# A change to a kernel

A Trainium2 kernel in raw Bass. Each change is traced through the code before it is run; then its result is given, and at the end why.

## The inputs

From the reference program:

~~~python
D_MODEL = 2048
BATCH = 1
SEQ = 256
DEPTH = 1
DEC_BATCH = 8
DEC_SEQ = 4
PAST_LEN = 2048
PAGE_SIZE = 128
RW_HEAD = 64
RW_WIDTH = D_MODEL // 2
RW_HEADS = RW_WIDTH // RW_HEAD
RW_DECAY_RANK = 64
RW_ICLR_RANK = 64
RW_COLS = 3 * RW_WIDTH + RW_DECAY_RANK + RW_ICLR_RANK
RW_SPLITS = (RW_WIDTH, 2 * RW_WIDTH, 3 * RW_WIDTH, 3 * RW_WIDTH + RW_DECAY_RANK)
GN_EPS = 64e-5
ML_HEADS = 4
ML_V_WIDTH = D_MODEL // 2
ML_QK_WIDTH = ML_V_WIDTH // 2
ML_DV = ML_V_WIDTH // ML_HEADS
ML_DQK = ML_QK_WIDTH // ML_HEADS
ML_CHUNK = 64
ML_COLS = 2 * ML_QK_WIDTH + 2 * ML_V_WIDTH + 2 * ML_HEADS
ML_SPLITS = (ML_QK_WIDTH, 2 * ML_QK_WIDTH, 2 * ML_QK_WIDTH + ML_V_WIDTH,
             2 * ML_QK_WIDTH + 2 * ML_V_WIDTH, 2 * ML_QK_WIDTH + 2 * ML_V_WIDTH + ML_HEADS)
POOL_WIDTH = D_MODEL // 2
POOL_WINDOWS = (2, 4, 8, 16)
POOL_GROUPS = len(POOL_WINDOWS)
POOL_GW = POOL_WIDTH // POOL_GROUPS
POOL_BUF = max(POOL_WINDOWS) - 1
N_BRANCH = 3
GATE_COLS = N_BRANCH * D_MODEL
~~~

The reference program's inputs, by name, type and shape:

~~~text
x_prompt: float32 [1, 256, 2048]
x_sample: float32 [8, 4, 2048]
cache_mem_k: float32 [1, 8, 256, 4, 128]
cache_mem_v: float32 [1, 8, 256, 4, 128]
state_rwkv_s: float32 [1, 8, 16, 64, 64]
state_rwkv_shift: float32 [1, 8, 3200]
state_mlstm_c: float32 [1, 8, 4, 128, 256]
state_mlstm_n: float32 [1, 8, 4, 128]
state_mlstm_m: float32 [1, 8, 4]
state_pool: float32 [1, 8, 15, 1024]
mem_prompt: float32 [1, 256, 2048]
g_mix: float32 [1, 2048]
w_in: float32 [1, 2048, 13448]
rw_mu: float32 [1, 3200]
rw_w0: float32 [1, 1024]
rw_w2: float32 [1, 64, 1024]
rw_a0: float32 [1, 1024]
rw_a2: float32 [1, 64, 1024]
rw_k_k: float32 [1, 1024]
rw_k_a: float32 [1, 1024]
rw_r_k: float32 [1, 1024]
rw_gn_w: float32 [1, 1024]
rw_gn_b: float32 [1, 1024]
ml_b_i: float32 [1, 4]
ml_b_f: float32 [1, 4]
ml_gn_w: float32 [1, 1024]
pool_w: float32 [1, 4, 256, 256]
pool_scale: float32 [1, 1024]
w_up_rwkv: float32 [1, 1024, 2048]
w_up_mlstm: float32 [1, 1024, 2048]
w_up_pool: float32 [1, 1024, 2048]
w_out: float32 [1, 2048, 2048]
g_xa: float32 [1, 2048]
g_mem: float32 [1, 2048]
xa_wq: float32 [1, 2048, 512]
xa_wk: float32 [1, 2048, 512]
xa_wv: float32 [1, 2048, 512]
xa_wo: float32 [1, 512, 2048]
g_moe: float32 [1, 2048]
moe_wr1: float32 [1, 2048, 4]
moe_br1: float32 [1, 4]
moe_wr2: float32 [1, 2048, 32]
moe_br2: float32 [1, 32]
moe_wg: float32 [1, 32, 2048, 256]
moe_wu: float32 [1, 32, 2048, 256]
moe_wd: float32 [1, 32, 256, 2048]
g_final: float32 [2048]
~~~

## The kernel

This version passes the check below. Parts that the changes do not touch are left out, as marked.

~~~python
from contextlib import ExitStack
import numpy as np
import concourse.bass as bass
from concourse import mybir
F32 = mybir.dt.float32
F32R = mybir.dt.float32r
ALU = mybir.AluOpType
ACT = mybir.ActivationFunctionType
AX = mybir.AxisListType
P = 128
D = 2048
KD = D // P
NPR = 256
NB, NL = 8, 4
NSM = NB * NL
T = NPR + NSM
HALF = D // 2
KH = HALF // P
RWT = 25
XW = 1 + NPR + NB * (1 + NL)
MLH, DQK, DV = 4, 128, 256
BUF = 15
PW = BUF + NPR + NB * (BUF + NL)
# ... lines 24 to 28 left out
FRONT = 11792
# ... lines 30 to 35 left out
def constants():
# ... lines 37 to 39 left out
    c["ident"] = (s == t)
# ... lines 41 to 46 left out
    c["ones_dv"] = np.full((P, P), 1.0 / DV)
    same = (s // NL == t // NL)[:, :NSM] & (s < NSM)
# ... lines 49 to 51 left out
    c["of_seq"] = ((s % NSM) // NL == np.arange(NB)[None, :])
    col = np.arange(T)
    first_ml = (col == 0) | ((col >= NPR) & ((col - NPR) % NL == 0))
# ... lines 55 to 57 left out
    c["head_row"] = (s == (np.arange(MLH * P) // P)[None, :])
# ... lines 59 to 61 left out
    at, o = {}, 0
    for n, a in c.items():
        at[n] = (o, o + a.shape[1])
        o += a.shape[1]
    return np.concatenate([a.astype(np.float32) for a in c.values()], 1), at
CONST, CONST_AT = constants()
# ... lines 68 to 76 left out
        self.sem = ctx.enter_context(nc.semaphore(name))
# ... lines 78 to 83 left out
    def at(self, step, i=0):
        return (i + self.lap) * self.n + self.place[step]
    def done(self, ins, step):
        assert self.steps[self.next % self.n] == step, (step, self.steps[self.next % self.n])
        self.next += 1
        ins.then_inc(self.sem, 1)
# ... lines 90 to 95 left out
def program(nc, A, O):
    with ExitStack() as ctx:
        at = {}
# ... lines 99 to 103 left out
        def placed(name, shape, over, words=0):
            return nc.alloc_sbuf_tensor_at(name, shape, F32, offset=at[over] + 4 * words)
        def sem(name, c=ctx):
            return c.enter_context(nc.semaphore(name))
        const = sb("const", [P, CONST.shape[1]])
        param = sb("param", [P, NPARAM])
        ring = sb("ring", [P, 4, SLOT])
        xn = sb("xn", [P, KD, T])
        mrg = sb("mrg", [P, KD, T])
        ps = ctx.enter_context(nc.psum_tensor("ps", [P, 8, 512], F32))
        def K(name, rows=P, a=0, b=None, base=0):
            lo, hi = CONST_AT[name]
            return const[base:base + rows, lo + a:(hi if b is None else lo + b)]
# ... lines 117 to 124 left out
        with ExitStack() as mix:
# ... lines 126 to 128 left out
            with ExitStack() as c:
                front = sb("front", [P, FRONT], c)
                stage_front(nc, ctx, A, O, locals())
            stage_rwkv(nc, ctx, A, O, locals())
            work = sb("work", [P, WORK], mix)
            cross = cross_places(locals())
            stage_merge(nc, ctx, A, O, locals())
            stage_cross(nc, ctx, A, O, locals())
        stage_moe(nc, ctx, A, O, locals())
# ... lines 138 to 140 left out
def stage_front(nc, ctx0, A, O, env):
    ring, xn, mrg, ps, const, param, K, par, rwx, o_ml, o_pool, rounded, placed = (
        env[k] for k in "ring xn mrg ps const param K par rwx o_ml o_pool rounded placed".split())
    with ExitStack() as ctx:
        sem = lambda n: ctx.enter_context(nc.semaphore(n))
        H = range(MLH)
        SUM_AFTER, SLOTS = 4, 3
        x_h, x_l = rounded("x_high", [P, KD, T], "xn"), rounded("x_rest", [P, KD, T], "mrg")
        raw, w_rest = placed("w_raw", [P, SLOTS, KD, P], "ring"), rounded("w_rest", [P, SLOTS, KD, P], "ring")
        high = rounded("w_high", [P, 2, KD, P], "ring", 6144)
        cst = placed("cst", [P, 2, NB, DV], "ring", 10240)
        poolx = placed("poolx", [P, KH, PW], "ring", 10240)
# ... lines 153 to 160 stand in the diff
        vt = placed("vt", [P, 3, 1024], "front", 4608)
        past_in = placed("past_in", [P, NPAST], "front", 4608)
        win = [placed(f"win{i}", [P, 2, PW], "front", 5792 + 848 * i) for i in range(2)]
        row = lambda j: placed(f"row{j}", [4, T], "front", 7680 + T * j)
        ig, fx, ln, lf, bcum, g, M, m, emt = (row(j)[:, :] for j in range(9))
        wprev, ws = ln, fx
        mean = [placed(f"mean{h}", [P, T], "front", 7680 + T * j) for h, j in enumerate((0, 5, 1, 6))]
        sq = placed("sq", [P, 2, T], "front", 7680 + T * 3)
        sout = placed("sout", [P, RWT, 9], "front", 7680 + T * 8)
        rstd = placed("rstd", [P, T], "front", 10272)
        square, dn = placed("square", [P, T], "front", 10560), placed("dn", [P, T], "front", 10560)
        gt, nout = placed("gt", [P, 24], "front", 10848), placed("nout", [P, MLH, 9], "front", 10872)
        small = placed("small", [P, 42], "front", 10912)
        expo, wts = placed("expo", [P, 416], "front", 10960), placed("wts", [P, 416], "front", 11376)
        gif = placed("gif", [8, T], "front", 10960)
        pout = placed("pout", [P, KH, 9, BUF], "o_ml")
        n_in = small[:, 0:32].rearrange("p (h b) -> p h b", h=MLH)
        b_i, b_f, m_prev = small[0:4, 32:33], small[0:4, 33:34], small[0:4, 34:42]
        seq = lambda a: a[:, NPR:T].rearrange("p (b l) -> p b l", l=NL)
        bl = lambda a: a.rearrange("p (b l) -> p b l", l=NL)
        loaded, past, constants_in, small_in, pool_w = (sem(f"f_{n}") for n in "loaded past const small poolw".split())
        x_in = [sem(f"f_x{n}") for n in range(4)]
        slot = [sem(f"f_slot{s}") for s in range(SLOTS)]
        squares, rooted, summed, variance, inverse = (sem(f"f_{n}") for n in "squares rooted summed var inverse".split())
        x_high, x_rest, w_high, w_low, high_used, tile_done, evac, carried = (
# ... lines 186 to 192 stand in the diff
        pe_steps, dve_steps, act_steps, pool_steps = ["fg", "gt"] + heads("pool") + turned, [], [], []
        dve_steps = ["fx", "ig", "mn", "lf", "bcum", "g", "gmax", "M", "m", "wd", "wl"]
        act_steps = ["abs", "exp", "ln", "emt", "wprev", "ws", "gt"] + heads("pool") + turned
# ... lines 196 to 205 stand in the diff
        a = Steps(ctx, nc, "f_act", act_steps)
        g_ = Steps(ctx, nc, "f_pool", pool_steps + ["pout", "ktm0", "ktm1", "gain", "y0", "o0", "ktm2", "y1", "o1", "ktm3", "y2", "o2", "y3"])
        def bank(t):
            return t if t < POOL_TILES else (2, 6)[t % 2]
# ... lines 210 to 212 left out
        def outputs(t):
            if t < LORA:
                return [(poolx[:, t, BUF:PS0], 0, NPR, False),
                        (poolx[:, t, PS0:PW].rearrange("p (b r) -> p b r", b=NB)[:, :, BUF:BUF + NL], NPR, T, True)]
            if t == GIF:
                return [(gif[:, :], 0, T, False)]
            if t == LORA or t >= RW0:
                to = rwx[:, RWT - 1 if t == LORA else t - RW0, :]
                return [(to[:, 1:1 + NPR], 0, NPR, False),
                        (to[:, 1 + NPR:XW].rearrange("p (b l) -> p b l", b=NB)[:, :, 1:1 + NL], NPR, T, True)]
            return [(mlu[:, t - Q0 if t < O0 else t - O0 + 8, :], 0, T, False)]
        def finish(tt, h):
            o = o_ml[:, 2 * h:2 * h + 2, :]
            return tt(o, o, mean[h][:, :].unsqueeze(1).to_broadcast([P, 2, T]), ALU.mult)
        block = ctx.enter_context(nc.Block())
        @block.sync
        def _(sp):
# ... lines 230 to 234 left out
            def state_in(h):
                if h >= 2:
                    sp.wait_ge(c_out[h % 2], 16)
                else:
                    sp.wait_ge(g_.sem, g_.at("pout"))
# ... lines 240 to 246 stand in the diff
            for n in range(4):
                sp.dma_start(x[:, 4 * n:4 * n + 4, :], A["xT"][:, 4 * n:4 * n + 4, :]).then_inc(x_in[n], 16)
            for t in range(SLOTS):
                weights(t)
            sp.dma_start(const[:, :], A["const"][:, :]).then_inc(constants_in, 16)
# ... lines 252 to 254 left out
            for t in range(SLOTS, TILES):
                next_weights(t)
                if t == V0 + 7:
                    sp.wait_ge(g_.sem, g_.at("pout"))
                    sp.dma_start(O["pool"][:, :, :, :], pout[:, :, :, :]).then_inc(pool_out, 16)
                    state_in(0)
                    state_in(1)
                for h in H[:-1]:
                    if t == O0 + 8 * h + 10:
                        state_out(h)
                    if t == O0 + 8 * h + 11 and h + 2 < MLH:
                        state_in(h + 2)
            sp.wait_ge(v.sem, v.at("m"))
            sp.dma_start(O["ml_m"][:, :], m).then_inc(stored, 16)
            state_out(MLH - 1)
            sp.wait_ge(v.sem, v.at(f"n{MLH - 1}"))
            sp.dma_start(O["ml_n"][:, :, :], nout[:, :, :]).then_inc(stored, 16)
            sp.wait_ge(tile_done, TILES)
            sp.dma_start(ring[:, 1, :], A["w_gate"][1, 0, :, :]).then_inc(env["first_gate"], 16)
            sp.wait_ge(v.sem, v.at("sout"))
            sp.dma_start(O["shift"][:, :, :], sout[:, :, :]).then_inc(stored, 16)
            sp.wait_ge(stored, 48)
# ... lines 277 to 283 stand in the diff
            def tile(t):
                pe.wait_ge(w_high, t + 1)
                if t >= POOL_TILES:
                    pe.wait_ge(evac, t - 1 if t >= POOL_TILES + 2 else bank(t) + 1)
                o = ps[:, bank(t), 0:T]
# ... lines 289 to 310 left out
            def turn_values(e):
# ... lines 312 to 314 left out
                for c in range(3):
                    n = P if c < 2 else NSM
                    b = (0, 1, 3, 4, 5, 7)[3 * e + c]
                    for j in range(4):
                        ins = nc.tensor.transpose(ps[0:n, b, j * P:(j + 1) * P], mlu[:, 8 + 4 * e + j, c * P:c * P + n], ident)
                    q.done(ins, f"vt{c}{e}")
            def scores(h):
                qh, kh = mlu[:, h, :], mlu[:, 4 + h, :]
                if h:
                    pe.wait_ge(v.sem, v.at(f"n{h - 1}"))
                    pe.wait_ge(a.sem, a.at(f"cp{h - 1}"))
# ... lines 326 to 332 left out
                sel = const[0:4, CONST_AT["head_row"][0] + h * P:CONST_AT["head_row"][0] + (h + 1) * P]
# ... lines 334 to 336 left out
                for c in range(3):
                    n = P if c < 2 else NSM
                    ins = nc.tensor.transpose(ps[0:n, 7, c * P:(c + 1) * P], kh[:, c * P:c * P + n], ident)
                q.done(ins, f"k{h}")
            def numerators(h):
# ... lines 342 to 363 stand in the diff
                for o, r0, r1 in ((ps[:, 7, 0:DV], vt[:, 0, h * DV:(h + 1) * DV], vt[:, 1, h * DV:(h + 1) * DV]),
                                  (ps[:, 7, DV:DV + 1], K("ones")[:, 0:1], K("ones")[:, 0:1])):
                    mm(o, kt[:, 0, :], r0, start=True, stop=False)
                    mm(o, kt[:, 1, :], r1, start=False, stop=True)
                q.done(mm(ps[:, 7, DV + 1:DV + 1 + NB], kt[0:NSM, 2, :], K("of_seq", NSM), start=True, stop=True), f"u{h}")
            def decode_state(h, part):
# ... lines 370 to 374 left out
                for j in range(4):
                    b = j + 4 * (part == "B")
                    ins = mm(ps[:, 4 + j // 2, j % 2 * DV:(j % 2 + 1) * DV], ktm[:, b, :], vt[0:NSM, 2, h * DV:(h + 1) * DV],
                             start=True, stop=True)
                q.done(ins, f"d{part}{h}")
            def mean_square(h):
                pe.wait_ge(a.sem, a.at(f"sq{h}"))
                pe.wait_ge(v.sem, v.at(f"w{min(h + 1, MLH - 1)}"))
                if h:
                    pe.wait_ge(v.sem, v.at(f"v{h - 1}"))
                for e in range(2):
                    ins = mm(ps[:, 0, 0:T], K("ones_dv"), sq[:, e, :], start=(e == 0), stop=(e == 1))
# ... lines 387 to 390 left out
            for t in range(O0):
# ... lines 392 to 398 left out
                if t == GIF + 3:
                    pe.wait_ge(evac, GIF + 1)
                    q.done(mm(ps[0:4, 0, 0:T], const[0:8, CONST_AT["ident"][0] + 4:CONST_AT["ident"][0] + 8], gif[:, :],
                              start=True, stop=True), "fg")
                if t == GIF + 9:
                    pe.wait_ge(a.sem, a.at("ws"))
                    for c in range(3):
                        n = P if c < 2 else NSM
                        for i, r in enumerate((g, ws)):
                            ins = nc.tensor.transpose(ps[0:n, 7, c * 8 + 4 * i:c * 8 + 4 * i + 4], r[:, c * P:c * P + n],
                                                      K("ident", 4, 0, 4))
# ... lines 410 to 415 left out
            for h in H:
# ... lines 417 to 427 left out
                if h == MLH - 1:
# ... lines 429 to 431 left out
        def _(act):
            fn = nc.scalar.activation
            def split(t):
# ... lines 435 to 440 left out
                fn(high[:, t % 2, :, :], raw[:, t % SLOTS, :, :], ACT.Copy).then_inc(w_high, 1)
            def gates():
                act.wait_ge(v.sem, v.at("fx"))
                a.done(fn(ln, fx, ACT.Abs), "abs")
                act.wait_ge(a.sem, a.at("abs"))
# ... lines 446 to 455 left out
            def values(e):
                for c in range(3):
# ... lines 458 to 460 left out
                    a.done(fn(vt[0:n, c, e * 512:(e + 1) * 512], ps[0:n, b, :], ACT.Copy), f"vt{c}{e}")
            def square_of(h):
# ... lines 463 to 465 left out
                a.done(fn(sq[:, :, :], o_ml[:, 2 * h:2 * h + 2, :], ACT.Square), f"sq{h}")
            def root_of(h):
                act.wait_ge(v.sem, v.at(f"v{h}"))
                a.done(fn(mean[h][:, :], mean[h][:, :], ACT.Sqrt), f"root{h}")
# ... lines 470 to 473 left out
            for k in range(KD):
                if k % 4 == 0:
                    act.wait_ge(x_in[k // 4], 16)
                fn(x_h[:, k, :], x[:, k, :], ACT.Copy, scale=par("g_mix", k)).then_inc(x_high, 1)
            for t in range(-1, O0):
# ... lines 479 to 486 left out
                if t == GIF + 10:
                    act.wait_ge(q.sem, q.at("gt"))
                    fn(gt[:, 0:16], ps[:, 7, 0:16], ACT.Copy)
                    a.done(fn(gt[0:NSM, 16:24], ps[0:NSM, 7, 16:24], ACT.Copy), "gt")
                if GIF + 11 <= t < GIF + 15:
                    h = t - GIF - 11
                    act.wait_ge(q.sem, q.at(f"pool{h}"))
                    for e in range(2):
                        ins = fn(o_pool[:, 2 * h + e, :], ps[:, 4 + e, 0:T], ACT.Copy, scale=par("pool_scale", 2 * h + e))
# ... lines 496 to 499 left out
            for h in H:
                act.wait_ge(q.sem, q.at(f"b{h}"))
                if h >= 2:
                    act.wait_ge(v.sem, v.at(f"cB{h - 2}"))
                a.done(fn(wps[h % 2][:, :], ps[:, 3, T:T + NSM], ACT.Copy), f"wp{h}")
                act.wait_ge(v.sem, v.at(f"x{h}"))
# ... lines 506 to 520 stand in the diff
                    a.done(fn(mlu[:, 8:16, :], mlu[:, 8:16, :], ACT.Sigmoid), "sig")
                splits(h, 3)
                if h:
                    root_of(h - 1)
                if h == MLH - 1:
                    square_of(h)
                splits(h, 4)
                if h == MLH - 1:
                    root_of(h)
        @block.vector
        def _(dve):
# ... lines 532 to 535 left out
            def evacuate(t):
# ... lines 537 to 540 left out
                for o, lo, hi, by_seq in outputs(t):
                    n = 8 if t == GIF else P
                    src, by = ps[0:n, bank(t), lo:hi], rstd[0:n, lo:hi]
                    if by_seq:
                        src, by = bl(src), bl(by)
# ... lines 546 to 557 left out
            def gate_rows():
# ... lines 559 to 576 left out
                v.done(tt(seq(wprev), m_prev.unsqueeze(2).to_broadcast([4, NB, NL]), seq(M), ALU.subtract), "wd")
                ts(ws[:, 0:NPR], g[:, 0:NPR], M[:, NPR - 1:NPR], None, ALU.subtract)
                v.done(tt(seq(ws), seq(g), seq(M)[:, :, NL - 1:NL].to_broadcast([4, NB, NL]), ALU.subtract), "wl")
            def distances(h):
                gp = lambda c, n=P: gt[0:n, 8 * c + h:8 * c + h + 1]
                dve.wait_ge(q.sem, q.at(f"b{h}"))
                ts(expo[:, 0:NPR], ps[:, 1, 0:NPR], gp(0), 0.0, ALU.subtract, ALU.max)
                ts(expo[:, NPR:384], ps[:, 1, P:NPR], gp(1), 0.0, ALU.subtract, ALU.max)
# ... lines 585 to 593 stand in the diff
                v.done(tt(wts[0:NSM, 384:416], ps[0:NSM, 0, 384:416], expo[0:NSM, 384:416], ALU.mult), f"w{h}")
                dve.wait_ge(v.sem, v.at(f"w{h}"))
                for c in range(2):
                    tt(wts[:, c * NPR:c * NPR + P], wts[:, c * NPR:c * NPR + P], K("lt_le")[:, P:2 * P], ALU.mult)
                v.done(tt(wts[0:NSM, 384:416], wts[0:NSM, 384:416], K("seq_lt_le", NSM)[:, NSM:2 * NSM], ALU.mult), f"wm{h}")
# ... lines 599 to 605 left out
            def outcome(h):
                dve.wait_ge(a.sem, a.at(f"abs{h}"))
# ... lines 608 to 615 left out
            def last_of_seq(h):
                return bl(wps[h % 2][:, :])[:, :, NL - 1]
            def normaliser(h):
                dve.wait_ge(a.sem, a.at(f"cp{h}"))
                nc.vector.tensor_copy(nout[:, h, 0:1], ps[:, 7, DV:DV + 1])
                tt(nout[:, h, 1:9], n_in[:, h, :], last_of_seq(h), ALU.mult).then_inc(scanned, 1)
                dve.wait_ge(scanned, 2 + h)
                v.done(tt(nout[:, h, 1:9], nout[:, h, 1:9], ps[:, 7, DV + 1:DV + 1 + NB], ALU.add), f"n{h}")
            def state(h, part):
                dve.wait_ge(q.sem, q.at(f"d{part}{h}"))
                for j in range(4):
                    b = j + 4 * (part == "B")
                    ins = stt(out=cst[:, h % 2, b, :], in0=cst[:, h % 2, b, :], scalar=wps[h % 2][:, NL * b + NL - 1:NL * b + NL],
                              in1=ps[:, 4 + j // 2, j % 2 * DV:(j % 2 + 1) * DV], op0=ALU.mult, op1=ALU.add)
# ... lines 630 to 633 left out
            def inverse_of(h):
                dve.wait_ge(a.sem, a.at(f"root{h}"))
# ... lines 636 to 658 left out
            for h in H:
# ... lines 660 to 677 left out
                if h == MLH - 1:
                    variance_of(h)
                step(t + 7)
            inverse_of(MLH - 1)
            evacuate(TILES - 1)
            tt(xn[:, 0:JOIN, :], x_h[:, 0:JOIN, :], x_l[:, 0:JOIN, :], ALU.add).then_inc(joined, 1)
            dve.wait_ge(g_.sem, g_.at(f"y{MLH - 1}"))
            dve.wait_ge(v.sem, v.at(f"rs{MLH - 1}"))
            v.done(finish(tt, MLH - 1), "o3")
            dve.wait_ge(joined, 1)
            tt(xn[:, 0:JOIN, :], xn[:, 0:JOIN, :], rstd[:, :].unsqueeze(1).to_broadcast([P, JOIN, T]), ALU.mult)
# ... lines 689 to 691 left out
        def _(pool):
# ... lines 693 to 715 left out
            for h in H:
# ... lines 717 to 730 left out
                for k in range(2):
                    ins = ts(d[:, k, NPR:T].rearrange("p (b l) -> p b l", b=NB),
                             src[:, k, PS0:PW].rearrange("p (b r) -> p b r", b=NB)[:, :, BUF:BUF + NL], 1.0 / w, None, ALU.mult)
# ... lines 734 to 736 left out
                g_.done(tt(d[:, :, 0:16], src[:, :, BUF:BUF + 16], inv.unsqueeze(1).to_broadcast([P, 2, 16]), ALU.mult), f"first{h}")
# ... lines 738 to 740 left out
                for k in range(2):
                    dd = d[:, k, NPR:T].rearrange("p (b l) -> p b l", b=NB)
                    ins = tt(dd, dd, x_[:, k, PS0:PW].rearrange("p (b r) -> p b r", b=NB)[:, :, BUF:BUF + NL], ALU.subtract)
                g_.done(ins, f"d{h}")
            for k in range(KH):
                nc.gpsimd.tensor_copy(pout[:, k, 0, :], poolx[:, k, PS0 - BUF:PS0])
# ... lines 747 to 752 stand in the diff
                    pool.wait_ge(q.sem, q.at(f"dB{h - 1}"))
                g_.done(tt(ktm[:, :, :], kt[0:NSM, 2, :].unsqueeze(1).to_broadcast([NSM, NB, P]),
                           K("of_seq", NSM).unsqueeze(2).to_broadcast([NSM, NB, P]), ALU.mult), f"ktm{h}")
            def gated(h):
                pool.wait_ge(a.sem, a.at(f"sq{h}"))
                o = o_ml[:, 2 * h:2 * h + 2, :]
                g_.done(tt(o, o, mlu[:, 8 + 2 * h:10 + 2 * h, :], ALU.mult), f"y{h}")
# ... lines 760 to 765 left out
            pool.wait_ge(a.sem, a.at("sig"))
            for k in range(KH):
                ins = ts(mlu[:, 8 + k, :], mlu[:, 8 + k, :], par("ml_gn", k), None, ALU.mult)
            g_.done(ins, "gain")
            pool.wait_ge(g_.sem, g_.at("gain"))
            for h in H[:-1]:
                gated(h)
                finished(h)
                if h + 2 < MLH:
                    by_sequence(h + 2)
            gated(MLH - 1)
# ... lines 777 to 779 left out
            tt(xn[:, JOIN:KD, :], xn[:, JOIN:KD, :], rstd[:, :].unsqueeze(1).to_broadcast([P, KD - JOIN, T]), ALU.mult)
def stage_rwkv(nc, ctx0, A, O, env):
    ring, xn, mrg, ps, const, param, K, par, rwx, o_ml, o_pool = (
        env[k] for k in "ring xn mrg ps const param K par rwx o_ml o_pool".split())
    with ExitStack() as ctx:
        sem = lambda n: ctx.enter_context(nc.semaphore(n))
        sb = lambda n, s: ctx.enter_context(nc.sbuf_tensor(n, s, F32))
# ... lines 787 to 813 left out
        seq = lambda x: x[:, NPR:T].rearrange("p (b l) -> p b l", l=NL)
# ... lines 815 to 818 left out
        pe_steps = ["G00", "z", "a", "ss", "U00", "G01", "U01", "tr0", "tr1", "tr2"]
        pe_steps += [f"bk{x}{h}" for x in H for h in H] + ["sk0", "sk1", "w0", "w1"]
        fill_after = {1: "G10", 2: "U10", 5: "U11"}
        for l in LV:
            pe_steps += [f"z{l}"] + ([] if l == 0 else [f"t{l}", f"u{l}"] if l < 6 else [f"u{l}"])
            if l in fill_after:
                pe_steps += [fill_after[l]]
            if l < 2:
                pe_steps += [f"sz{l}"] + ([f"su{l}"] if l else [])
        pe_steps += ["g0", "gs", "sa0", "sas", "y0", "ys", "s0", "g1", "sa1", "y1", "s1", "ds", "G11", "mean", "bonus", "var"]
        q = Steps(ctx, nc, "w_pe", pe_steps)
# ... lines 830 to 842 left out
        act_steps = ["kksq", "tz", "ta", "root", "G00", "ek", "er", "ekap", "ec", "G01", "tr0", "tr1", "tr2"]
        for l in LV:
            act_steps += ([f"z{l}"] if l else []) + (["sz1"] if l == 1 else [])
            if l == 1:
                act_steps += ["G10"]
        act_steps += ["g0", "gs", "sa0", "sas", "g1", "sa1", "ys", "G11", "sq", "groot"]
        a = Steps(ctx, nc, "w_act", act_steps)
# ... lines 850 to 864 left out
        def _(sp):
# ... lines 866 to 882 left out
            def store(i):
                sp.wait_ge(v.sem, v.at("s1", i))
                settled(sp)
                sp.dma_start(tile(O["rw_p"], i), st1[:, :]).then_inc(stp_out, 16)
                sp.wait_ge(v.sem, v.at("dsp", i))
                settled(sp)
                sp.dma_start(O["rw_s"][bass.ds(i, 1), :, :, :].rearrange("o p b v -> (o p) b v"), sts[:, :, :]).then_inc(st_out, 16)
# ... lines 890 to 907 left out
        def _(pe):
            mm, ident = nc.tensor.matmul, K("ident")
            pe.sem_inc(q.sem, q.n)
            w = [ring[:, s, :].rearrange("p (k n) -> p k n", k=KD) for s in (1, 0, 2)]
            with pe.Fori(0, N) as i:
# ... lines 913 to 948 left out
                for c in range(3):
                    n = P if c < 2 else NSM
                    for j, src in enumerate((v_, kb[:, 0, :], kb[:, 1, :])):
                        ins = nc.tensor.transpose(ps[0:n, (5, 6, 2)[c], j * P:(j + 1) * P], src[:, c * P:c * P + n], ident)
# ... lines 953 to 980 left out
                for l in LV:
# ... lines 982 to 985 left out
                    for j in range(4):
                        ins = mm(ps[:, 6, j * P:(j + 1) * P], xm[:, l % 2, j, :], ident if l == 0 else tm[:, j, :],
                                 start=True, stop=True)
                    q.done(ins, f"z{l}")
                    if l == 0:
# ... lines 991 to 993 left out
                        for h in H:
                            ins = mm(ps[0:NSM, 4, h * NSM:(h + 1) * NSM], sxm[:, 0, h, :], K("ident", NSM)[:, 0:NSM], start=True, stop=True)
# ... lines 996 to 1032 left out
                for h in H:
                    o = ps[0:NSM, 4, P + 64 * h:P + 64 * h + 64]
                    mm(o, sk[:, h, 0, 0, :], vt(2, h, NSM), start=True, stop=False)
                    ins = mm(o, K("ident", NSM)[:, 0:NSM], s0t[0:NSM, h, :], start=False, stop=True)
# ... lines 1037 to 1056 left out
                for h in H:
                    o = ps[hs(h), 3, NPR:T]
                    ins = mm(o, s0t[NSM:64, h, :], const[NSM:64, CONST_AT["ident"][0] + NSM:CONST_AT["ident"][0] + 64],
# ... lines 1060 to 1102 left out
                pe.wait_ge(a.sem, a.at("sq", i))
                q.done(mm(ps[:, 2, 0:T], K("heads_mean"), csm, start=True, stop=True), "var")
        @block.scalar
        def _(act):
# ... lines 1107 to 1110 left out
            with act.Fori(0, N) as i:
# ... lines 1112 to 1118 left out
                a.done(fn(ek, ek, ACT.Sqrt), "root")
# ... lines 1120 to 1130 left out
                for c in range(3):
                    n = P if c < 2 else NSM
                    act.wait_ge(q.sem, q.at(f"tr{c}", i))
                    a.done(fn(tok[0:n, c, :], ps[0:n, (5, 6, 2)[c], 0:3 * P], ACT.Copy), f"tr{c}")
                for l in range(1, 7):
                    act.wait_ge(q.sem, q.at(f"z{l}", i))
                    act.wait_ge(q.sem, q.at(f"u{l - 1}", i)) if l > 1 else act.wait_ge(v.sem, v.at("w1", i))
                    a.done(fn(zm, ps[:, 6, :].rearrange("p (j t) -> p j t", j=4), ACT.Copy), f"z{l}")
                    if l == 1:
                        act.wait_ge(q.sem, q.at("sz1", i))
                        a.done(fn(sz[:, :, :], ps[0:NSM, 4, 0:64].rearrange("p (h t) -> p h t", h=2), ACT.Copy), "sz1")
# ... lines 1142 to 1146 left out
                a.done(fn(rhs[:, 0, :], ps[:, 4, 0:P], ACT.Copy), "g0")
                act.wait_ge(q.sem, q.at("gs", i))
                a.done(fn(rhs[0:NSM, 2, :], ps[0:NSM, 4, P:2 * P], ACT.Copy), "gs")
                act.wait_ge(q.sem, q.at("sas", i))
                a.done(fn(nsa[:, 0, :], ps[:, 5, 0:P], ACT.Copy, scale=-1.0), "sa0")
                act.wait_ge(q.sem, q.at("sas", i))
                a.done(fn(nsa[0:NSM, 2, :], ps[0:NSM, 5, P:2 * P], ACT.Copy, scale=-1.0), "sas")
                act.wait_ge(q.sem, q.at("g1", i))
                fn(rhs[:, 1, 0:64], ps[:, 4, 0:64], ACT.Copy)
                a.done(fn(rhs[:, 1, 64:128], ps[:, 5, 0:64], ACT.Copy), "g1")
                act.wait_ge(q.sem, q.at("sa1", i))
                a.done(fn(nsa[:, 1, :], ps[:, 4, P:2 * P], ACT.Copy, scale=-1.0), "sa1")
                act.wait_ge(q.sem, q.at("y1", i))
                act.wait_ge(v.sem, v.at("dsp", i))
                fn(er[:, NPR:T], ps[:, 3, NPR:T], ACT.Copy)
                a.done(fn(sg, ps[:, 6, 0:T], ACT.Copy), "ys")
# ... lines 1163 to 1166 left out
                a.done(fn(csm, ekap, ACT.Square), "sq")
# ... lines 1168 to 1170 left out
        def _(dve):
            ts, tt, stt = nc.vector.tensor_scalar, nc.vector.tensor_tensor, nc.vector.scalar_tensor_tensor
            dxs = dx[:, NPR + 1:XW].rearrange("p (b l) -> p b l", b=NB)[:, :, 0:NL]
            now = lambda x: x[:, 1 + NPR:XW].rearrange("p (b l) -> p b l", b=NB)[:, :, 1:1 + NL]
# ... lines 1175 to 1191 left out
            with dve.Fori(0, N) as i:
# ... lines 1193 to 1215 left out
                WA("root")
# ... lines 1217 to 1242 left out
                for x in H:
                    for h in H:
                        WQ(f"bk{x}{h}")
                        out = (kkm, bbm)[x][:, h, :, :, :].rearrange("p c x t -> p c (x t)")
                        v.done(tt(out, ps[:, 3 + 2 * x + h, :].rearrange("p (c n) -> p c n", c=2),
                                  K("lt_le").unsqueeze(1).to_broadcast([P, 2, 256]), ALU.mult), f"bk{x}{h}")
                for h in H:
                    WQ(f"sk{h}")
                    v.done(tt(sk[:, h, :, :, :].rearrange("p x y t -> p x (y t)"),
                              ps[0:NSM, 2 + h, 0:128].rearrange("p (x n) -> p x n", x=2),
                              K("seq_lt_le", NSM).unsqueeze(1).to_broadcast([NSM, 2, 64]), ALU.mult), f"sk{h}")
                for h in H:
# ... lines 1255 to 1257 left out
                    v.done(tt(wtmp.rearrange("p (b n) -> p b n", b=NB), ps[0:64, 4 + h, :].rearrange("p (b n) -> p b n", b=NB),
                              K("of_seq", 64).unsqueeze(2).to_broadcast([64, NB, 64]), ALU.mult), f"wm{h}")
# ... lines 1260 to 1263 left out
                for l in LV:
                    if l == 0:
                        one4 = K("ident").unsqueeze(1).to_broadcast([P, 4, P])
                        one2 = K("ident", NSM)[:, 0:NSM].unsqueeze(1).to_broadcast([NSM, 2, NSM])
# ... lines 1268 to 1303 left out
                v.done(tt(sts[:, :, :], sts[:, :, :], seq(er)[:, :, NL - 1:NL].to_broadcast([P, NB, 64]), ALU.mult), "dsp")
# ... lines 1305 to 1321 left out
        def _(pool):
            tt = nc.gpsimd.tensor_tensor
            pool.sem_inc(g_.sem, g_.n)
            def spread(out, src):
                return tt(out, src.unsqueeze(1).to_broadcast([NSM, NB, P]),
                          K("of_seq", NSM).unsqueeze(2).to_broadcast([NSM, NB, P]), ALU.mult)
            with pool.Fori(0, N) as i:
                bb = bbm[:, :, :, 0, :].rearrange("p h c t -> p (h c) t")
                for l in LV:
# ... lines 1331 to 1336 left out
                    g_.done(tt(xm[:, l % 2, :, :], bb, K(f"level{LEVELS[l]}").unsqueeze(1).to_broadcast([P, 4, P]), ALU.mult), f"x{l}")
                    if l < 2:
                        if l == 0:
                            pool.wait_ge(v.sem, v.at("sk1", i))
                        g_.done(tt(sxm[:, l, :, :], sk[:, :, 1, 0, :],
                                   K(f"seq_level{LEVELS[l]}", NSM).unsqueeze(1).to_broadcast([NSM, 2, NSM]), ALU.mult), f"sx{l}")
# ... lines 1343 to 1354 left out
class Norm:
    def __init__(self, nc, ctx, name, src, out, gain, bank, width, tmp):
        self.nc, self.src, self.out, self.gain, self.bank, self.width = nc, src, out, gain, bank, width
        self.sq, self.rstd = tmp[:, 0:2, 0:width], tmp[:, 2, 0:width]
# ... lines 1359 to 1361 left out
        self.mean, self.rooted = new("mean"), new("root")
        self.inverse = new("inverse")
        self.done = new("done")
    def act(self, act, ready=None):
        for k in range(KD):
# ... lines 1367 to 1370 left out
            self.nc.scalar.activation(self.sq[:, k % 2, :], self.src[:, k, :], ACT.Square).then_inc(self.squared, 1)
        act.wait_ge(self.mean, 1)
        self.nc.scalar.activation(self.rstd, self.rstd, ACT.Sqrt).then_inc(self.rooted, 1)
    def pe(self, pe, ps, ones):
        for k in range(KD):
            pe.wait_ge(self.squared, k + 1)
            self.nc.tensor.matmul(ps[:, self.bank, 0:self.width], ones, self.sq[:, k % 2, :], start=(k == 0),
# ... lines 1378 to 1388 left out
def of_own_seq(x):
    return x.rearrange("p (b n) -> p b n", n=NSM + NL)[:, :, 0:NL]
def cross_places(env):
    placed, rounded = env["placed"], env["rounded"]
# ... lines 1393 to 1397 left out
def stage_merge(nc, ctx0, A, O, env):
    ring, xn, mrg, ps, const, K, par, rwx, rounded, placed = (
        env[k] for k in "ring xn mrg ps const K par rwx rounded placed".split())
# ... lines 1401 to 1405 left out
    with ExitStack() as ctx:
        sem = lambda n: ctx.enter_context(nc.semaphore(n))
# ... lines 1408 to 1458 left out
        def _(sp):
# ... lines 1460 to 1488 left out
            sp.dma_start(O["mk"][:, :, :], mkt[:, :, :]).then_inc(caches["kv_out"], 16)
            sp.wait_ge(mv_out, 2)
            sp.dma_start(O["mv"][:, :, :], mv[:, :, :]).then_inc(caches["kv_out"], 16)
        @block.tensor
        def _(pe):
            mm, ident = nc.tensor.matmul, K("ident")
# ... lines 1495 to 1519 left out
            for j in range(TILES):
# ... lines 1521 to 1537 left out
                if j == KD + 2 * XH:
                    evacuated(pe, KD + 2 * XH - 1)
                    for m in range(2):
                        for h in range(XH):
                            ins = nc.tensor.transpose(ps[:, 2 + m, h * P:(h + 1) * P], vt[:, h, m * P:(m + 1) * P], ident)
                        ins.then_inc(turned, 1)
        @block.scalar
        def _(act):
            copy = lambda out, src: nc.scalar.activation(out, src, ACT.Copy)
# ... lines 1547 to 1587 left out
            for j in range(TILES):
# ... lines 1589 to 1601 left out
                if KD <= j < KD + XH:
                    for k in range(4 * (j - KD), 4 * (j - KD) + 4):
                        evacuated(act, k)
                        nc.scalar.activation(xq_h[:, k, :], res[:, k, :], ACT.Copy, scale=par("g_xa", k)).then_inc(q_high, 1)
# ... lines 1606 to 1613 left out
        def _(dve):
# ... lines 1615 to 1657 left out
            for j in range(TILES):
# ... lines 1659 to 1682 left out
                if j >= KD + 2 * XH:
# ... lines 1684 to 1686 left out
                    h, by_seq = j - KD - 2 * XH, lambda x: x.rearrange("p (b l) -> p b l", l=NL)
                    tt(qt[:, h, :], ps[:, 4 + j % 4, 0:NPR], acc_r[:, 0:NPR], ALU.mult)
                    tt(of_own_seq(qs[:, h * 256:h * 256 + 288]), by_seq(ps[:, 4 + j % 4, NPR:T]), by_seq(acc_r[:, NPR:T]),
                       ALU.mult).then_inc(added, 1)
        @block.gpsimd
        def _(pool):
            tt = nc.gpsimd.tensor_tensor
            def add_square(acc, x, k, done):
# ... lines 1695 to 1698 left out
                sq = square[:, 0:acc.shape[1]]
                tt(sq, x, x, ALU.mult).then_inc(done, 1)
                pool.wait_ge(done, 2 * k)
                tt(acc, acc, sq, ALU.add).then_inc(done, 1)
# ... lines 1703 to 1717 left out
def stage_cross(nc, ctx0, A, O, env):
    ring, res, ps, const, K, rounded, placed = (env[k] for k in "ring xn ps const K rounded placed".split())
    kc, vc, mkt, mv, qt, qs, high = (env["cross"][k] for k in "kc vc mkt mv qt qs high".split())
    caches = env["caches"]
    with ExitStack() as ctx:
# ... lines 1723 to 1732 left out
        J = range(9)
# ... lines 1734 to 1737 left out
        pe_steps = ["s0", "s1"] + sum([ahead("s", j) + [f"t{j}"] + ([f"o{j - 1}"] if j else []) + (["seen"] if j == 6 else []) for j in J], []) + ["o8"]
        q = Steps(ctx, nc, "x_pe", pe_steps + [f"w{j}" for j in range(KD)])
# ... lines 1740 to 1763 left out
        def _(pe):
            mm, ident = nc.tensor.matmul, K("ident")
# ... lines 1766 to 1801 left out
            for j in J:
# ... lines 1803 to 1807 left out
                for m in range(2):
                    ins = nc.tensor.transpose(ps[:, 2 + j % 2, m * P:(m + 1) * P], pr[:, j % 3, m * P:(m + 1) * P], ident)
# ... lines 1810 to 1812 left out
                if j == 6:
                    pe.wait_ge(a.sem, a.at("seen"))
                    q.done(nc.tensor.transpose(ps[:, 4, P:2 * P], seen[:, :], ident), "seen")
# ... lines 1816 to 1831 left out
        def _(act):
# ... lines 1833 to 1839 left out
            def results(j):
                act.wait_ge(q.sem, q.at("seen" if order[j] is None else f"o{j}"))
                src, out = attended(j, ot_h)
                a.done(fn(out, src, ACT.Copy), f"o{j}")
            def split(n):
# ... lines 1845 to 1847 left out
                a.done(fn(high_of(n), block_of(ring, n), ACT.Copy), f"h{n}")
            exponentials(0)
            for j in J:
# ... lines 1851 to 1855 left out
                if order[j] is None:
                    act.wait_ge(cleared, 1)
                    for m in range(2):
                        out = psq[:, m, :, :].rearrange("p h (b n) -> p h b n", n=NSM + NL)[:, :, :, 0:NL]
                        ins = fn(out, ps[:, 2 + j % 2, m * P:(m + 1) * P].rearrange("p (h b l) -> p h b l", h=XH, l=NL), ACT.Copy)
                else:
                    ins = fn(pt[:, j % 2, :, :], ps[:, 2 + j % 2, 0:2 * P].rearrange("p (m n) -> p m n", m=2), ACT.Copy)
                a.done(ins, f"t{j}")
                if j == 5:
                    act.wait_ge(q.sem, q.at("o4"))
                    a.done(fn(seen[:, :], ps[:, 4, 0:P], ACT.Copy), "seen")
# ... lines 1867 to 1911 left out
def stage_moe(nc, ctx0, A, O, env):
    ring, res, xn, ps, const, K, par = (env[k] for k in "ring xn mrg ps const K par".split())
# ... lines 1914 to 1917 left out
    with ExitStack() as ctx:
        sem = lambda n: ctx.enter_context(nc.semaphore(n))
        sb = lambda n, s, t=F32: ctx.enter_context(nc.sbuf_tensor(n, s, t))
# ... lines 1921 to 1959 left out
        pe_steps = ["t", "u0"] + [f"s{k}" for k in range(KH)] + ["u1"] + [f"s{k}" for k in range(KH, KD)]
        q = Steps(ctx, nc, "e_pe", pe_steps + ["u2", "x0", "u3", "x1", "x2", "h", "x3"] + [f"d{n}" for n in range(4)])
# ... lines 1962 to 1970 left out
        def _(sp):
# ... lines 1972 to 1992 left out
            for n in range(0, KD, 4):
                sp.wait_ge(nf.done, n + 4)
                sp.dma_start(O["y"][:, n:n + 4, :], xn[:, n:n + 4, :]).then_inc(stored, 16)
            sp.wait_ge(stored, 64)
        @block.tensor
        def _(pe):
            mm, ident = nc.tensor.matmul, K("ident")
# ... lines 2000 to 2134 left out
                def placed(g):
                    if last:
                        a.left_out(act, f"x{g}", i)
                        return
                    act.wait_ge(q.sem, q.at(f"x{g}", i))
                    a.done(place(g), f"x{g}")
# ... lines 2141 to 2341 left out
OUTS = {"y": (P, KD, T), "mk": (P, XH, MEM), "mv": (P, 2, XH * P), "rw_p": (KH, P, 64), "rw_s": (KH, P, NB, 64), "ml_n": (P, MLH, 9), "ml_m": (MLH, T), "shift": (P, RWT, 9), "pool": (P, KH, 9, BUF), "ml_cp": (MLH, P, DV),
# ... lines 2343 to 2359 left out
def kernel(**inputs):
# ... lines 2361 to 2365 left out
    O = {n: nc.dram_tensor(f"out_{n}", s, F32, kind="ExternalOutput").ap() for n, s in OUTS.items()}
# ... lines 2367 to 2369 left out
~~~

## The check

Each version is built for the chip and then run in the instruction-level simulator with its race detector on. The run must end, and the outputs must be finite and agree with the reference within bounds. A version can fail by a data race, a semaphore race, a deadlock, NaN or inf, wrong values, a read of memory that it has not written, or a refusal by the build. The simulator fills memory that was never written with NaN and refuses most reads of bytes that still belong to an earlier tile.

## Change 1, to the kernel above

~~~diff
--- before.py
+++ after.py
@@ -153,8 +153,9 @@
         pw = placed("pw", [P, 4, 2, 256], "ring", 14336)
         ktm = placed("ktm", [NSM, NB, P], "ring", 14336)
         kt = placed("kt", [P, 3, P], "ring", 15360)
-        cp = [placed(f"cp{i}", [P, DV], "ring", 15744 + DV * i) for i in range(2)]
-        qw, qn = placed("qw", [P, NSM], "ring", 16256), placed("qn", [P, NSM], "ring", 16288)
+        cp = placed("cp", [P, DV], "ring", 15744)
+        qz, qn = placed("qz", [P, NB * (NSM + NL)], "ring", 16000), placed("qn", [P, NSM], "ring", 16288)
+        cq = placed("cq", [2 * NSM, DV], "ring", 14336)
         wps = [placed(f"wps{i}", [P, NSM], "ring", 16320 + NSM * i) for i in range(2)]
         mlu = placed("mlu", [P, 16, T], "front")
         x = placed("x_in", [P, KD, T], "front")
@@ -186,7 +187,7 @@
             sem(f"f_{n}") for n in "xh xl wh wl used tile evac carried".split())
         c_in = [sem(f"f_c{i}") for i in range(2)]
         c_out = [sem(f"f_co{i}") for i in range(2)]
-        cp_out = [sem(f"f_cpo{i}") for i in range(2)]
+        cp_out, qz_zero = sem("f_cpo"), sem("f_qz")
         stored, pool_out, scanned, joined = sem("f_stored"), sem("f_poolout"), sem("f_inner"), sem("f_joined")
         heads = lambda *steps: [f"{s}{h}" for h in H for s in steps]
         turned = [f"vt{c}{e}" for e in range(2) for c in range(3)]
@@ -196,10 +197,10 @@
         for h in H:
             of_last = lambda s: [f"{s}{h - 1}"] if h else []
             at_end = lambda *s: [f"{x}{h}" for x in s] if h == MLH - 1 else []
-            pe_steps += [f"{x}{h}" for x in ("s", "b", "k", "n", "u", "dA")] + of_last("q") + [f"dB{h}"] + at_end("q")
+            pe_steps += [f"{x}{h}" for x in ("s", "b", "k", "c", "n", "u", "dA")] + of_last("q") + [f"dB{h}"] + at_end("q")
             dve_steps += [f"{x}{h}" for x in ("x", "qw", "qn", "w", "wm", "k", "max", "rec", "h", "n", "cA")]
             dve_steps += of_last("v") + [f"cB{h}"] + of_last("rs") + at_end("v", "rs")
-            act_steps += [f"wp{h}", f"e{h}", f"abs{h}"] + of_last("sq") + [f"cp{h}"] + ["sig"] * (h == 1) + of_last("root") + at_end("sq", "root")
+            act_steps += [f"wp{h}", f"e{h}", f"c{h}", f"abs{h}"] + of_last("sq") + [f"cp{h}"] + ["sig"] * (h == 1) + of_last("root") + at_end("sq", "root")
             pool_steps += [f"add{h}{i}" for i in range(h + 1)] + [f"mean{h}", f"first{h}", f"d{h}"]
         q = Steps(ctx, nc, "f_pe", pe_steps)
         v = Steps(ctx, nc, "f_dve", dve_steps + ["o3", "sout"])
@@ -240,7 +241,7 @@
                 sp.dma_start(cst[:, h % 2, :, :], A["c_in"][h, :, :, :]).then_inc(c_in[h % 2], 16)
             def state_out(h):
                 sp.wait_ge(a.sem, a.at(f"cp{h}"))
-                sp.dma_start(O["ml_cp"][h, :, :], cp[h % 2][:, :]).then_inc(cp_out[h % 2], 16)
+                sp.dma_start(O["ml_cp"][h, :, :], cp[:, :]).then_inc(cp_out, 16)
                 sp.wait_ge(v.sem, v.at(f"cB{h}"))
                 sp.dma_start(O["ml_cs"][h, :, :, :], cst[:, h % 2, :, :]).then_inc(c_out[h % 2], 16)
             sp.dma_start(param[:, :], A["param"][:, :]).then_inc(loaded, 16)
@@ -277,7 +278,7 @@
             sp.wait_ge(pool_out, 16)
             for i in range(2):
                 sp.wait_ge(c_out[i], 32)
-                sp.wait_ge(cp_out[i], 32)
+            sp.wait_ge(cp_out, 16 * MLH)
         @block.tensor
         def _(pe):
             mm, ident = nc.tensor.matmul, K("ident")
@@ -342,22 +343,26 @@
                 pe.wait_ge(v.sem, v.at(f"wm{h}"))
                 if h:
                     pe.wait_ge(v.sem, v.at(f"cB{h - 1}"))
+                pe.wait_ge(c_in[h % 2], 16 * (h // 2 + 1))
+                for b in range(NB):
+                    ins = mm(ps[NSM:2 * NSM, 0, 0:DV], qz[:, NSM * b:NSM * b + NSM], cst[:, h % 2, b, :], start=(b == 0), stop=(b == NB - 1))
+                q.done(ins, f"c{h}")
                 w0, w1, wsm = wts[:, 0:NPR], wts[:, NPR:384], wts[0:NSM, 384:416]
                 one = K("ones")
                 mm(ps[:, 1, 0:NPR], one, w0, start=True, stop=False)
                 mm(ps[:, 1, P:NPR], one, w1, start=False, stop=False)
                 mm(ps[:, 1, NPR:T], K("ones", NSM), wsm, start=False, stop=False)
                 mm(ps[:, 1, NPR:T], one, qn[:, :], start=False, stop=True)
-                pe.wait_ge(c_in[h % 2], 16 * (h // 2 + 1))
                 for e in range(2):
                     f = h * DV + e * P
                     o = ps[:, 4 + e, :]
                     mm(o[:, 0:NPR], vt[:, 0, f:f + P], w0, start=True, stop=False)
                     mm(o[:, P:NPR], vt[:, 1, f:f + P], w1, start=False, stop=False)
                     mm(o[:, NPR:T], vt[0:NSM, 2, f:f + P], wsm, start=False, stop=False)
-                    for b in range(NB):
-                        ins = mm(o[:, NPR + NL * b:NPR + NL * b + NL], cst[:, h % 2, b, e * P:(e + 1) * P],
-                                 qw[:, NL * b:NL * b + NL], start=False, stop=(b == NB - 1))
+                pe.wait_ge(a.sem, a.at(f"c{h}"))
+                own = const[NSM:2 * NSM, CONST_AT["ident"][0] + NSM:CONST_AT["ident"][0] + 2 * NSM]
+                for e in range(2):
+                    ins = mm(ps[:, 4 + e, NPR:T], cq[NSM:2 * NSM, e * P:(e + 1) * P], own, start=False, stop=True)
                 q.done(ins, f"n{h}")
             def prompt_state(h):
                 pe.wait_ge(v.sem, v.at(f"k{h}"))
@@ -506,15 +511,17 @@
                 fn(expo[:, 0:384], expo[:, 0:384], ACT.Exp, scale=-1.0)
                 a.done(fn(expo[0:NSM, 384:416], expo[0:NSM, 384:416], ACT.Exp, scale=-1.0), f"e{h}")
                 splits(h, 0)
+                act.wait_ge(q.sem, q.at(f"c{h}"))
+                a.done(fn(cq[NSM:2 * NSM, :], ps[NSM:2 * NSM, 0, 0:DV], ACT.Copy), f"c{h}")
                 act.wait_ge(q.sem, q.at(f"n{h}"))
                 a.done(fn(dn[:, :], ps[:, 1, 0:T], ACT.Abs), f"abs{h}")
                 splits(h, 1)
                 if h:
                     square_of(h - 1)
                 act.wait_ge(q.sem, q.at(f"u{h}"))
-                if h >= 2:
-                    act.wait_ge(cp_out[h % 2], 16)
-                a.done(fn(cp[h % 2][:, :], ps[:, 7, 0:DV], ACT.Copy), f"cp{h}")
+                if h:
+                    act.wait_ge(cp_out, 16 * h)
+                a.done(fn(cp[:, :], ps[:, 7, 0:DV], ACT.Copy), f"cp{h}")
                 splits(h, 2)
                 if h == 1:
                     act.wait_ge(evac, RW0)
@@ -585,9 +592,11 @@
                 v.done(ts(expo[0:NSM, 384:416], ps[0:NSM, 1, NPR:T], gp(2, NSM), 0.0, ALU.subtract, ALU.max), f"x{h}")
             def weights(h):
                 dve.wait_ge(a.sem, a.at(f"wp{h}"))
-                v.done(tt(qw[:, :], mlu[:, h, NPR:T], wps[h % 2][:, :], ALU.mult), f"qw{h}")
+                if h == 0:
+                    dve.wait_ge(qz_zero, 1)
+                v.done(tt(of_own_seq(qz[:, :]), bl(mlu[:, h, NPR:T]), bl(wps[h % 2][:, :]), ALU.mult), f"qw{h}")
                 dve.wait_ge(v.sem, v.at(f"qw{h}"))
-                v.done(tt(bl(qn[:, :]), bl(qw[:, :]), n_in[:, h, :].unsqueeze(2).to_broadcast([P, NB, NL]), ALU.mult), f"qn{h}")
+                v.done(tt(bl(qn[:, :]), of_own_seq(qz[:, :]), n_in[:, h, :].unsqueeze(2).to_broadcast([P, NB, NL]), ALU.mult), f"qn{h}")
                 dve.wait_ge(a.sem, a.at(f"e{h}"))
                 dve.wait_ge(q.sem, q.at(f"s{h}"))
                 tt(wts[:, 0:384], ps[:, 0, 0:384], expo[:, 0:384], ALU.mult)
@@ -747,6 +756,7 @@
                 ins = nc.gpsimd.tensor_copy(pout[:, k, 1:9, :], poolx[:, k, PS0:PW].rearrange("p (b r) -> p b r", b=NB)[:, :, NL:NL + BUF])
             g_.done(ins, "pout")
             pool.wait_ge(a.sem, a.at(f"pool{MLH - 1}"))
+            nc.gpsimd.memset(qz[:, :], 0.0).then_inc(qz_zero, 1)
             def by_sequence(h):
                 pool.wait_ge(v.sem, v.at(f"k{h}"))
                 if h:
~~~

### Trace

1. Hunks in order.
 - Placement: `cp` becomes one [128,256] buffer at ring word 15744, `qw` becomes `qz` [128,288] at 16000, and `cq` [64,256] is new at 14336.
 - Semaphores: the pair `cp_out[0..1]` becomes one `cp_out`, and `qz_zero` is added.
 - Step lists: PE gains `c{h}` between `k` and `n`; ACT gains `c{h}` between `e` and `abs`.
 - SP: `state_out` sends `cp[:, :]`, and the last wait is `16 * MLH`.
 - PE numerators: 8 matmuls into `ps[32:64, 0, 0:256]`, then two identity matmuls from `cq` into banks 4 and 5, columns 256:288. The `c_in` wait moves up.
 - ACT: a copy of bank 0 to `cq`; the `cp` wait changes.
 - DVE: `qw{h}` writes `qz` through `of_own_seq`, and `qn{h}` reads it so.
 - Pool: a memset of `qz` after `pool{MLH - 1}`.

2. Space inside the ring, in words. `cst` is 2*8*256 = 4096, 10240 to 14336. `ktm` is 14336 to 15360, `kt` 15360 to 15744, `cp` 15744 to 16000, `qz` 8*36 = 288, 16000 to 16288, `qn` to 16320, `wps` to 16384. Nothing meets except `cq`, 14336 to 14592, which lies over `ktm`. Every access to `cq` is `cq[NSM:2 * NSM, ...]`, partitions 32 to 63, while `ktm` has shape `[NSM, NB, P]`, partitions 0 to 31. The bytes are disjoint.

3. `pw` covers 14336 to 16384, so do `qz`, `cq` and `cp` overwrite pool weights still in use? The memset follows `pool.wait_ge(a.sem, a.at(f"pool{MLH - 1}"))`, and ACT's pool3 follows `q.at("pool3")`, the last pool matmul. `cq` and `cp` are written after PE steps `c0` and `u0`, which come later on the PE. Ordered.

4. Does any lane of `qz` stay unwritten? The memset fills all 288 words before `dve.wait_ge(qz_zero, 1)`, and that wait precedes qw0. Later heads rewrite only the same 32 positions, 36b+l. PE's `c0` waits on `wm0`, which follows qw0 on the DVE. So the reads meet zeros or fresh values. The memset needs only pool3, which precedes wp0 on ACT, so no cycle arises here.

5. Slice arithmetic. For b=0, `qz[:, 0:32]` holds positions 0 to 3. For b=3, words 96 to 127 hold position 108+l, column 12+l; the neighbours 72+l and 144+l are outside. For b=7, words 224 to 255 hold 252+l, column 28+l; 216+l is outside. Each slice holds only its own sequence, at columns 4b+l. The sum over b in `ps[32:64, 0, 0:256]` is therefore, per query row, its own sequence's product with `cst[:, h % 2, b, :]`. The second matmul gives `cq` transposed by an identity: `own` is rows 32:64 and columns 32:64 of `ident`. Output [128,32] at columns 256:288 has value index on partitions, as the removed lines gave. Both operands start at partition 32 and K is 32 in both; the first output's M=32 starts at partition 32. All are legal starts.

6. Accumulation bits. The `start` of `c{h}` clears bank 0 on quadrant 1 only, for one group of 8, and nothing else is open in bank 0. The Trainium skill's PSUM page says a first matmul clears the whole bank on the quadrants it writes and that a later one without the flag overwrites where clear. In banks 4 and 5 the `w0` matmul clears, the `wsm` matmul overwrites 256:288 and sets the bits, and `cq` adds. Nothing between starts in those banks, since e=1 starts bank 5 only.

7. Bank 0 sharing. Is the score matrix still wanted when `c{h}` overwrites partitions 32 to 63? DVE reads bank 0 up to `w{h}`, and numerators begins with `pe.wait_ge(v.sem, v.at(f"wm{h}"))`, later than `w{h}`. The variance of h-2 is read by DVE before `cB{h-1}`, also awaited. On the far side, ACT's copy completes before `pe.wait_ge(a.sem, a.at(f"c{h}"))`, ahead of `n{h}` and of `mean_square(h - 1)`, which is the next printed writer of bank 0. Between those points PE writes only banks 1, 4 and 5.

8. PE writes from two row tiles to one bank: `wsm` uses rows 0 to 31 and `cq` rows 32 to 63. The PSUM page warns of collisions when such writes overlap in one bank. In bank 4, three bank 5 matmuls, two of them over all rows, sit between. In bank 5, the `wsm` matmul and its `cq` matmul have the bank 4 `cq` matmul and a wait on ACT between them. That wait may already be satisfied, so on the chip the spacing is not a semaphore order. The tensor page states that matmuls start and end in program order, and the two bank 5 writers are separated by a whole 32-column matmul on the same row tile as the second. No overlap is demonstrated; a small doubt remains.

9. Reuse of `cq` and `qz`. ACT writes `cq` for h after `q.at(c{h})`, and PE's reads for h-1 ended at `n{h-1}`, earlier on the same counter. DVE rewrites `qz` for h after `q.at(b{h})` in `distances`, later than `c{h-1}`. `qn{h}` reads `qz` after `v.at(qw{h})`. All closed.

10. `cst`: `c{h}` reads after the moved `c_in[h % 2]` wait, 16 for h=0,1 and 32 for h=2,3. DVE updates `cst` after `dA{h}`, later on the PE than `c{h}`. Ordered.

11. `cp_out`. ACT at h=1,2,3 waits for 16, 32, 48. The store of h is issued after `a.at(cp{h})`, and `cp{h}` itself waited for all h earlier stores, so only one is in flight and no mixture of increments can meet a wait. The end wait is 64. Does SP reach the store in time? `state_out(h-1)` sits at t = O0 + 8(h-1) + 10 = O0 + 8h + 2, after loading into the slot used by tile O0 + 8h - 1. That tile belongs before head h's group by the 8-per-head count, so it does not need `cp{h}`. The `cp` transfer is issued before the wait on `cB{h-1}`. No cycle appears; the body of `next_weights` is left out.

12. The new PE-on-ACT dependency. PE `n{h}` needs ACT `c{h}`, which comes after `splits(h, 0)`. Could that split need a tile that PE issues after numerators? `high` has 2 halves, so the split of t would need tile t-2 used. Old ACT waited for `n{h}` after the same splits, but PE did not wait on ACT there, so the old order does not settle it. The lines with `splits` and PE's head loop are left out. PE's `c{h}` needs only `wm{h}`, `cB{h-1}` and `c_in`, none of them after `splits(h, 0)`. A cycle needs group 0 to run more than two tiles past numerators, and five groups share about eight tiles, so this is possible but nothing printed shows it.

13. Step order. PE code issues s, b, k, then `c` and `n` within numerators, matching the list. ACT code issues e, splits, c, abs, matching. Names `c0` to `c3` are new within each list. `of_own_seq` is a module function with n = 36, so 288 divides into 8 groups; the shapes [128,8,4] agree in all three operands.

14. Weighing. Values, bits and reuse close on printed lines. The riskiest new access is the write of bank 0 by `c{h}` followed by ACT's read into `cq`, closed by the `wm{h}` wait before it and the `a.at(c{h})` wait after it. The remaining risk is a deadlock through `splits(h, 0)`, with a row-tile collision in bank 5 behind it. Neither is shown by the code, so the forecast is a pass.

Verdict before the run: it passes the check (chance of passing: 82 in 100).

### Result

The version failed with a data race.

~~~text
PsumBankConflict: PSUM bank conflict (core 0): PE WRITE(ps) and the earlier PE WRITE(ps) both use PSUM bank 4, partitions 0-31, and nothing orders them: the earlier instruction is PE instruction #1416 and engine PE is only synchronized with PE instructions through #1409. PSUM collision: two Tensor Engine matmuls from different row tiles (stationary operands at SBUF partitions 0 and 32, tiling mode 32x128) write the same PSUM bank quadrant (partitions 0-127 and 0-127) without ordering. The PE array runs different row tiles of one tiling mode concurrently; on trn2 this is NRT error 1004 (PSUM_COLLISION) at 4 or more fp32 columns per matmul and silently wrong sums at 1-2 columns.
Prior Instruction I-1814 :  PE Matmult out=[dt.float32@ps_set+2304:[[4096, 128], [1, 32]]] in=[dt.float32@wts_93_set+384:[[416, 32], [1, 32]], dt.float32@vt_67_set+2048:[[3072, 32], [1, 128]]] start_tensor_calc=False stop_tensor_calc=False tile_size=(32, 128) tile_position=(0, 0) 
Current Instruction I-1819 :  PE Matmult wait:S[f_act]>=20 out=[dt.float32@ps_set+2304:[[4096, 128], [1, 32]]] in=[dt.float32@const_set+110880:[[3464, 32], [1, 32]], dt.float32@cq_62_set+8192:[[256, 32], [1, 128]]] start_tensor_calc=False stop_tensor_calc=True tile_size=(32, 128) tile_position=(32, 0) 
~~~

## Trying a fix

Step 8 found this pair and waved it off. In bank 4, I-1814 is the `wsm` matmul, I-1819 the `cq` one; the ACT wait orders PE only through #1409, the end of `c{h}`. Bank 5 repeats it. The repair tried here is to put both `wsm` writes before that wait.

~~~diff
--- before.py
+++ after.py
@@ -347,5 +347,4 @@
                 for b in range(NB):
                     ins = mm(ps[NSM:2 * NSM, 0, 0:DV], qz[:, NSM * b:NSM * b + NSM], cst[:, h % 2, b, :], start=(b == 0), stop=(b == NB - 1))
-                q.done(ins, f"c{h}")
                 w0, w1, wsm = wts[:, 0:NPR], wts[:, NPR:384], wts[0:NSM, 384:416]
                 one = K("ones")
@@ -359,5 +358,6 @@
                     mm(o[:, 0:NPR], vt[:, 0, f:f + P], w0, start=True, stop=False)
                     mm(o[:, P:NPR], vt[:, 1, f:f + P], w1, start=False, stop=False)
-                    mm(o[:, NPR:T], vt[0:NSM, 2, f:f + P], wsm, start=False, stop=False)
+                    ins = mm(o[:, NPR:T], vt[0:NSM, 2, f:f + P], wsm, start=False, stop=False)
+                q.done(ins, f"c{h}")
                 pe.wait_ge(a.sem, a.at(f"c{h}"))
                 own = const[NSM:2 * NSM, CONST_AT["ident"][0] + NSM:CONST_AT["ident"][0] + 2 * NSM]
~~~

The increment of `c{h}` now sits on the bank 5 `wsm` matmul, so ACT's copy and PE's wait on it order both `wsm` writes before either `cq` write. Matmuls complete in order, so the bank 0 product is finished too. Step order and counts stay, and PE has no wait in between that could close a cycle. Later heads and the left-out waits before `decode_state`, whose row-0 writes use banks 4 and 5, remain the risk. Chance of passing: 86 in 100.

The patched version passed the check.

The run confirms that the increment on the bank 5 `wsm` matmul closes the race in both banks for all heads, in the simulator; the patched version was not run on a chip. Both `wsm` writes were already issued ahead of the wait on ACT in the failing version, so the try's phrase about putting them before that wait is inexact: what was missing was that the wait covered their completion. The patch cures the fault and keeps the change. It gives up an overlap: ACT's copy of bank 0 into `cq` now waits for the matmuls into banks 1, 4 and 5 as well.

## Why change 1 failed

The rule is in the message and on the Trainium skill's PSUM page: different row tiles may not write one bank at the same time, and software must order them. In the kernel before the change the same `wsm` line was safe, because the matmuls that followed it contracted over all 128 rows of `cst` and `qw`, so no second short row tile wrote the bank.

Harm on a chip is unclear: overlap there is error 1004, yet three bank 5 matmuls stand between the named pair.

The trace in hindsight. Step 8 found the place and closed it wrongly. It set "matmuls start and end in program order" against a collision and concluded "No overlap is demonstrated". Program order of starts and ends does not keep two matmuls apart, since matmuls on different row tiles run together. The question was which completion the wait covers. In the failing version `pe.wait_ge(a.sem, a.at(f"c{h}"))` leads back through `act.wait_ge(q.sem, q.at(f"c{h}"))` to matmuls issued before `wsm`, so it orders nothing about `wsm`; the printed lines show that. Step 14 was therefore wrong that the code shows no row-tile fault, and it named bank 5 alone where the message names bank 4.

In bank 5 the only matmul between is the bank 4 `cq` one, which sits on another row tile than `wsm` and may run beside it, so that spacing is weaker than step 8 held.

Step 5 called the start partitions legal, which is true but was not the issue. The cycle doubted in step 12 did not occur: the patched version keeps the same waits, with PE's increment for `c{h}` even later, and its run ended.

To carry over. When a change makes a matmul with fewer than 128 contraction rows write a PSUM bank, in an open accumulation or not, compare its stationary start partition with that of the other short matmuls into the same quadrants of that bank. If they differ, trace whether a wait covers the earlier one's completion.
